# Two-layer modulated trunk with gated convolution and windowed pooling paths

A Trainium2 kernel in Tile, and a series of changes to it. Each change is traced through the code, then its result is given.

The kernel runs two layers over two token blocks of 1024, in three windows of working pools (`t`, `r`, `l`, `w`, `v`) beside fixed `slots` and `const` tiles. TensorE multiplies float32r operands split into a high and a low part, in the three passes of `PASSES`, and part of the in-projection is done in seven products per pair of weight blocks instead of eight, through the class `Sevenths`. ScalarE makes high parts and evicts banks, VectorE makes low parts and sums, and DMAs issued from the sync and gpsimd queues move weights, activations and spilled operands through DRAM tiles such as `sums` and `yin`. The order between engines comes from tracked accesses of each tile, DRAM tiles included. A tile receives a slot of its tag at its first write and gives it up after its last access.

## The inputs

The reference program's inputs, by name, type and shape:

~~~text
x: float32 [1, 2048, 1024]
c: float32 [1, 1024]
w_ada: float32 [2, 1024, 3072]
b_ada: float32 [2, 3072]
g_pre: float32 [2, 1024]
w_in: float32 [2, 1024, 3072]
w_conv: float32 [2, 3, 512]
w_pool: float32 [2, 4, 128, 128]
pool_scale: float32 [2, 512]
w_out: float32 [2, 1024, 1024]
g_post: float32 [2, 1024]
~~~

## The kernel

This version passes the check below. Parts that the changes do not touch are left out, as marked.

~~~python
from contextlib import ExitStack, contextmanager
import concourse.bass as bass
import concourse.tile as tile
from concourse import mybir
from concourse._compat import with_exitstack
F32 = mybir.dt.float32
F32R = mybir.dt.float32r
AF = mybir.ActivationFunctionType
ALU = mybir.AluOpType
P = 128
D = 1024
T = 2048
DEPTH = 2
KT = D // P
KH = KT // 2
HS = 512
TB = 1024
NB = T // TB
NH = TB // HS
NCG = 4
WINDOWS = (2, 4, 8, 16)
HALO = 16
EPS = 1e-6
UA, BA, CA, GA, UP, GP = 0, 4, 8, 12, 16, 20
V_ADA, V_PRE, V_POST, V_CONV, V_PS, V_N = 0, 24, 32, 40, 52, 56
WARM = 6
PLAIN = 2
@with_exitstack
def trunk(ctx: ExitStack, tc: tile.TileContext, xt, c, wada, vec, rcp, win, wupt, wpool, wout, out):
    nc = tc.nc
    const = ctx.enter_context(tc.tile_pool(name="const", bufs=1))
    slots = ctx.enter_context(tc.tile_pool(name="slots", bufs=1))
    held = {}
    @contextmanager
    def working(t, r, n, w, v):
        with ExitStack() as st:
            for name, bufs in (("t", t), ("r", r), ("l", n), ("w", w), ("v", v)):
                if bufs:
                    held[name] = st.enter_context(tc.tile_pool(name=name + str(t), bufs=bufs, reuse_waits="tile"))
            yield
    dram = ctx.enter_context(tc.tile_pool(name="dram", bufs=1, space=bass.MemoryType.DRAM))
    psm = ctx.enter_context(tc.tile_pool(name="psm", bufs=6, space=bass.MemoryType.PSUM))
    psa = ctx.enter_context(tc.tile_pool(name="psa", bufs=2, space=bass.MemoryType.PSUM))
    def tmp(name, dtype=F32):
        return held["t"].tile([P, HALO + TB], dtype, tag="t", name=name)
    def half(name, dtype=F32):
        return held["r"].tile([P, HS], dtype, tag="r", name=name)
    def landing(name, dtype=F32):
        return held["l"].tile([P, HS], dtype, tag="l", name=name)
    def slot(i, shape, name, dtype=F32R):
        return slots.tile(shape, dtype, tag=f"q{i}", name=name)
    def bank(name):
        return psm.tile([P, HS], F32, tag="mm", name=name)
    def aux(name):
        return psa.tile([P, HS], F32, tag="aux", name=name)
    vecs = const.tile([P, DEPTH, V_N], F32, name="vecs")
    cb = const.tile([P, D], F32, name="cb")
    rc = const.tile([P, NCG, HALO], F32, name="rc")
    ones = const.tile([P, P], F32R, name="ones")
    onesf = const.tile([P, P], F32, name="onesf")
    nc.vector.memset(onesf, 1.0 / D)
    nc.vector.tensor_copy(ones, onesf)
    mod = const.tile([P, DEPTH, 24], F32, name="mod")
    mod2 = const.tile([P, DEPTH, 24], F32, name="mod2")
    apre = const.tile([P, DEPTH, KT], F32, name="apre")
    gg = const.tile([P, DEPTH, KT], F32, name="gg")
    hz = [const.tile([P, NCG, 2], F32, name=f"hz{l}") for l in range(DEPTH)]
    hu = [const.tile([P, NCG, HALO], F32, name=f"hu{l}") for l in range(DEPTH)]
# ... lines 69 to 71 left out
    wu = {
        (l, g): dram.tile([P, KT, P], F32, name=f"wu{l}_{g}") for l in range(DEPTH) for g in range(NCG)
    }
    x1 = [dram.tile([P, KT, TB], F32, name=f"x1_{b}") for b in range(NB)]
    yin = {(l, b): dram.tile([P, KT, TB], F32, name=f"yin{l}_{b}") for l in range(DEPTH) for b in range(NB)}
    late = [dram.tile([P, KH, 3, HS], F32, name=f"late{n}") for n in range(DEPTH * NB)]
    late4 = dram.tile([P, KH, 2, TB], F32, name="late4")
    sums = {
        (l, n): dram.tile([P, 2, 4, KH * P], F32R, name=f"sums{l}_{n}") for l in range(DEPTH) for n in range(3 * NCG)
    }
    ysp = {
        (l, b): dram.tile([P, KT, TB], F32, name=f"ysp{l}_{b}") for l in range(DEPTH) for b in range(NB)
    }
    epsc = const.tile([P, 1], F32, name="epsc")
    nc.vector.memset(epsc, EPS)
    E2, E1 = 0.7, 1.22
    class Work:
        def __init__(self):
            self.q = []
        def run(self, us):
# ... lines 92 to 101 left out
        def drain(self):
            while self.q:
                self.run(1e9)
    class Paced:
        def __init__(self, tasks, lead, turns, abreast=2):
            self.tasks, self.lead, self.turns, self.abreast = list(tasks), lead, turns, abreast
            self.left = sum(t[2] for t in self.tasks)
            self.loaded = self.begun = 0
            self.active = []
            self.credit = 0.0
        def prime(self, upto):
            while self.loaded < min(len(self.tasks), upto):
                self.tasks[self.loaded][0]()
                self.loaded += 1
# ... lines 116 to 140 left out
        def drain(self):
            self.turns = 0
            while self.active or self.begun < len(self.tasks):
                self.run()
# ... lines 145 to 150 left out
    class Weights:
        def __init__(self, src, places, raw=None):
            self.src, self.places, self.raws, self.ws = src, places, {}, {}
            self.raw = raw or (lambda: held["w"].tile([P, HS], F32, tag="w", name="raw"))
            self.loaded = self.highs = self.settled = 0
# ... lines 156 to 161 left out
        def high(self, upto):
            self.load(upto)
            while self.highs < min(upto, len(self.src)):
                m = self.highs
                self.ws[m] = slot(self.places[m % len(self.places)], [P, 2, KH, P], "ws")
                nc.scalar.copy(self.ws[m][:, 0], self.raws[m].rearrange("p (a b) -> p a b", b=P))
                self.highs += 1
        def settle(self, upto):
            us = 0
            self.high(upto)
            while self.settled < min(upto, len(self.src)):
                m = self.settled
                t, raw = self.ws[m], self.raws.pop(m).rearrange("p (a b) -> p a b", b=P)
                nc.vector.tensor_tensor(t[:, 1], raw, t[:, 0].bitcast(F32), op=ALU.subtract)
                self.settled += 1
                us += E2
            return us
    def load_first(src, dst, raw, defer, lows):
        raw = raw.rearrange("p (a b) -> p a b", b=P)
        nc.sync.dma_start(raw, src)
        def part(n):
            d, r = dst[n], raw[:, n * KH : (n + 1) * KH]
            nc.scalar.copy(d[:, 0], r)
            lows.append(lambda: nc.vector.tensor_tensor(d[:, 1], r, d[:, 0].bitcast(F32), op=ALU.subtract))
# ... lines 186 to 188 left out
    def ada_dot(l, j, w):
        return nc.vector.scalar_tensor_tensor(
            w, w, 1.0, cb, op0=ALU.mult, op1=ALU.mult, accum_out=mod[:, l, j : j + 1]
        )
# ... lines 193 to 205 left out
        def load():
            for n in range(2):
                w.append(landing("adaw"))
                nc.sync.dma_start(w[n], wada[l, j][:, n * HS : (n + 1) * HS])
# ... lines 210 to 217 left out
        def steps():
            f()
            yield us
        return (lambda: None), steps, us
    def newton(r, v, a):
        nc.vector.scalar_tensor_tensor(a, v, -0.5, r, op0=ALU.mult, op1=ALU.mult)
        nc.vector.tensor_tensor(a, a, r, op=ALU.mult)
        nc.vector.scalar_tensor_tensor(r, a, 1.5, r, op0=ALU.add, op1=ALU.mult)
# ... lines 226 to 240 left out
    def mean_split(acc):
        ah, al = half("ah", F32R), half("al", F32R)
        split(acc, ah, al, nc.scalar, nc.vector)
        return ah, al
# ... lines 245 to 258 left out
    def x_src(l, k, o, n):
        if l == 0:
            return xt[k * P : (k + 1) * P, o : o + n]
        return x1[o // TB][:, k, o % TB : o % TB + n]
    def x_pair(l, q, o, n):
        if l == 0:
            return xt[2 * q * P : 2 * (q + 1) * P, o : o + n].rearrange("(k p) t -> p k t", p=P)
        return x1[o // TB][:, 2 * q : 2 * q + 2, o % TB : o % TB + n]
    def out_dst(k, o, n, m=1):
        return out[k * P : (k + m) * P, o : o + n]
# ... lines 269 to 272 left out
        def load():
            t.append(landing("xin"))
            nc.sync.dma_start(t[0], x_src(0, k, b * TB + s * HS, HS))
# ... lines 276 to 294 left out
        def mean():
            xstat[key] = mean_mm((ah, al))
        later(5, mean)
    def x_stat_end(b, s, accs, later):
        return (lambda: None), (lambda: stat_steps(accs.pop(s), (0, b, s), later)), E2
    def prenorm_hi(hi, l, k, u, r):
        nc.vector.scalar_tensor_tensor(u, u, apre[:, l, k : k + 1], r, op0=ALU.mult, op1=ALU.mult)
        nc.scalar.activation(hi, u, AF.Identity, bias=mod[:, l, k : k + 1])
    def prenorm_lo(hi, lo, l, k, u):
        nc.vector.scalar_tensor_tensor(lo, u, mod[:, l, k : k + 1], hi.bitcast(F32), op0=ALU.add, op1=ALU.subtract)
    PASSES = ((0, 0), (0, 1), (1, 0))
# ... lines 306 to 316 left out
    def load_wpool(l):
        wp[l] = const.tile([P, NCG, P], F32, tag="wp", name="wp")
        nc.sync.dma_start(wp[l], wpool[l])
    def mix_task(l, g, n, later):
        raw = []
        def load():
            raw.append(landing("wupt"))
            nc.sync.dma_start(raw[0].rearrange("p (a b) -> p a b", b=P), wupt[l, g][:, n * KH : (n + 1) * KH])
        def steps():
            ps = aux("ps_wu")
            for k in range(KH):
                o = slice(k * P, (k + 1) * P)
                nc.tensor.matmul(ps[:, o], lhsT=raw[0][:, o], rhs=wp[l][:, g, :], start=True, stop=True)
            yield 0.6
            yield None
            t = half("wk")
            nc.scalar.copy(t, ps)
            nc.gpsimd.dma_start(wu[l, g][:, n * KH : (n + 1) * KH], t.rearrange("p (a b) -> p a b", b=P))
        return load, steps, 0.6
    PAIRS = [(kind, i) for i in range(NCG) for kind in ("P", "A", "B")]
    COL = {"ua": UA, "ba": BA, "ca": CA, "ga": GA, "up": UP, "gp": GP}
    PAIR_OF = {"A": ("ua", "ca"), "P": ("up", "gp"), "B": ("ba", "ga")}
    def w_src(l, kind, i, half=None):
        w = wu[l, i] if kind == "up" else win[l, COL[kind] + i]
        return w if half is None else w[:, half * KH : (half + 1) * KH]
    def sum_task(l, n, u, wide):
        kind, i = PAIRS[n]
        rs = []
        cols = slice(u * 2 * P, (u + 1) * 2 * P)
        pair = lambda t: t.rearrange("p (a b) -> p a b", b=2 * P)
        def load():
            if wide:
                both = tmp("raw01", F32R)
            for h in (0, 1):
                rs.append(pair(both[:, h * HS : (h + 1) * HS] if wide else landing(f"raw{h}", F32R)))
                for row in (1, 0):
                    src = w_src(l, PAIR_OF[kind][row], i)[:, h * KH + 2 * u : h * KH + 2 * u + 2]
                    nc.sync.dma_start(rs[h][:, 1 - row].bitcast(F32).rearrange("p (a b) -> p a b", b=P), src)
        def steps():
            r0, r1 = [t.bitcast(F32) for t in rs]
            x, xh = pair(half("s13", F32R)), pair(half("s13h", F32R))
            xf = x.bitcast(F32)
            tt = nc.vector.tensor_tensor
            a21, a11, a22, a12 = r0[:, 0], r0[:, 1], r1[:, 0], r1[:, 1]
            tt(xf[:, 0], a21, a22, op=ALU.add)
            tt(xf[:, 1], a11, a21, op=ALU.subtract)
            tt(r0[:, 1], xf[:, 0], a11, op=ALU.subtract)
            tt(r1[:, 1], a12, r0[:, 1], op=ALU.subtract)
            yield 4 * 0.4
            yield None
            nc.scalar.copy(xh, xf)
            for t in rs:
                nc.scalar.copy(t[:, 0], t.bitcast(F32)[:, 1])
            yield None
            tt(x, xf, xh.bitcast(F32), op=ALU.subtract)
            for t in rs:
                tt(t[:, 1], t.bitcast(F32)[:, 1], t.bitcast(F32)[:, 0], op=ALU.subtract)
            dst = sums[l, n]
            nc.gpsimd.dma_start(dst[:, 0, 0:4:2, cols].bitcast(F32), xh.bitcast(F32))
            nc.gpsimd.dma_start(dst[:, 1, 0:4:2, cols].bitcast(F32), xf)
            for m in range(2):
                nc.gpsimd.dma_start(dst[:, :, 1 + 2 * m, cols].bitcast(F32), rs[m].bitcast(F32))
            yield E2 + 0.8
        return load, steps, E2 + 2.4
    START_ORDER = [("ua", 0), ("ua", 1)] + [(kind, i) for i in range(2) for kind in ("ca", "ba", "ga")]
    START_ORDER += [(kind, i) for i in range(2) for kind in ("up", "gp")]
    START_ORDER += [(kind, i) for i in range(2, NCG) for kind in ("ua", "up", "ca", "gp", "ba", "ga")]
    IN_ORDER = [(kind, i) for i in range(NCG) for kind in ("ua", "up", "ca", "gp", "ba", "ga")]
    def windows(l, b, g, u):
# ... lines 386 to 402 left out
    def conv(l, i, t, z, o, n):
        wc = lambda j: vecs[:, l, V_CONV + j * NCG + i : V_CONV + j * NCG + i + 1]
        nc.vector.tensor_scalar(t, z[:, 2 + o : 2 + o + n], wc(2), None, op0=ALU.mult)
        yield 0.7 * n / TB
# ... lines 407 to 410 left out
    def pool_gate(l, g, pd, sg):
        nc.vector.scalar_tensor_tensor(pd, pd, vecs[:, l, V_PS + g : V_PS + g + 1], sg, op0=ALU.mult, op1=ALU.mult)
    class Later:
        def __init__(self):
            self.now, self.q = 0, []
        def __call__(self, n, f):
            self.q.append((self.now + n, f))
# ... lines 418 to 423 left out
        def flush(self):
            while self.q:
                self.tick()
    def in_phase(l, b, hrhs, tasks, later, started, yplaces, wplaces, nxt, ws=None, opening=None, some=None):
# ... lines 428 to 430 left out
        def put_y(k, t, o, n):
            if some:
                nc.gpsimd.dma_start(yin[l, b][:, k, o : o + n], t)
                return
            for h in halves(o, n):
# ... lines 436 to 449 left out
        def use_gp(g, o, n, pss):
# ... lines 451 to 456 left out
            yield E1
            yield from put_y(NCG + g, m, 0, TB)
        def use_ua(i, o, n, pss):
            if o == 0:
# ... lines 461 to 511 left out
        for part in (range(0, 3), range(3, first)) if started else ():
            ps1 = {n: bank("ps_in") for n in part} if part[0] == 0 else {}
            for n, k in [(n, k) for k in range(KT) for n in part] if ps1 else [(n, k) for n in part for k in range(KT)]:
                if n not in ps1:
                    ps1[n] = bank("ps_in")
                    work.run(5)
                if n == 4 and k == 0:
                    for _, steps, _ in mixes:
                        for _ in steps():
# ... lines 521 to 525 left out
                if k == KT - 1:
                    kind, i = order[n]
                    work.q.append(use[kind](i, HS, HS, [ps1[n]]))
                if n == 4 and k == KT - 1:
                    ws.load(2)
                if n == 5 and k == KT - 1:
                    ws.high(1)
                    ws.load(3)
# ... lines 534 to 541 left out
        for n in range(first, len(order)):
# ... lines 543 to 545 left out
            for k in range(KT):
# ... lines 547 to 553 left out
                if k % KH == 1:
                    free -= ws.settle(hh + 3)
                turn = KT * (n - first) + k
                if n == len(order) - 1 and k == 2:
                    nxt.load(1)
                if n == len(order) - 1 and k > KH:
                    if k == KH + 1:
                        nxt.high(2)
                        nxt.load(3)
                    else:
                        free -= nxt.settle(k - KH - 1)
                if opening and turn in OPENING:
                    opening(OPENING.index(turn))
                    free = 0
                free = work.run(free)
                if not opening or turn > OPENING[-1]:
                    bg.run(free + 1 if free > 0 else 0)
            work.q.append(use[kind](i, 0, TB, ps))
        work.drain()
        bg.drain()
        later.flush()
        return y
    OPENING = (0, 4, 7, 9, 11, 13)
    def in_weights(l, order, first, places):
        return Weights([w_src(l, *order[n], h) for n in range(first, len(order)) for h in range(2)], places)
    PRODUCTS = (
        ("A11", "B11"), ("S2", "T2"), ("S3", "T3"), ("S1", "T1"), ("A12", "B21"), ("A22", "T4"), ("S4", "B22"),
    )
    EARLY = ("B11", "T2", "T3", "T1")
    LATE = ("B21", "T4", "B22")
    QUARTER = {"A11": (0, 0), "A12": (0, 1), "A22": (1, 1)}
    SUM = {"S1": 0, "S2": 1, "S3": 2, "S4": 3}
    LOAD, HIGH, SETTLE = 6, 4, 3
    class Sevenths:
        def __init__(self, l, ring, pairs, made=False):
            self.l, self.ring, self.pairs, self.made = l, ring, pairs, made
            self.ops, self.raws = {}, {}
            self.nm = 7 * len(pairs)
            self.loaded = self.highs = self.settled = 0
        def place(self, m):
            self.ops[m] = slot(self.ring[m % len(self.ring)], [P, 2, KH, P], "ws")
            return self.ops[m]
        def quarter(self, n, row, part):
            kind, i = self.pairs[n]
            t = held["w"].tile([P, HS], F32, tag="w", name="raw")
            nc.sync.dma_start(t.rearrange("p (a b) -> p a b", b=P), w_src(self.l, PAIR_OF[kind][row], i, part))
            return t
        def load(self, upto):
            while self.loaded < min(upto, self.nm):
                m = self.loaded
                n, q = divmod(m, 7)
                a = PRODUCTS[q][0]
                if a in SUM and not self.made:
                    kind, i = self.pairs[n]
                    t = self.place(m)
                    nc.gpsimd.dma_start(t.rearrange("p a b c -> p a (b c)"), sums[self.l, PAIRS.index((kind, i))][:, :, SUM[a]])
                elif not self.made:
                    self.raws[m] = self.quarter(n, *QUARTER[a])
                elif q == 0:
                    self.raws[m] = self.raws[m + 1] = self.quarter(n, 0, 0)
                    self.raws[m + 2] = self.quarter(n, 1, 0)
                    self.raws[m + 5] = self.quarter(n, 1, 1)
                elif q == 4:
                    self.raws[m] = self.raws[m + 2] = self.quarter(n, 0, 1)
                self.loaded += 1
        def add(self, m):
            tt = nc.vector.tensor_tensor
            if m % 7 == 1:
                self.low(m)
                r11, r21, r22 = self.raws[m], self.raws[m + 1], self.raws[m + 4]
                s1 = self.raws[m + 2] = half("s1")
                tt(s1, r21, r22, op=ALU.add)
                tt(r21, r11, r21, op=ALU.subtract)
                tt(r11, s1, r11, op=ALU.subtract)
                self.s2 = r11
                return 3 * E2
            if m % 7 == 6:
                self.low(m - 1)
                tt(self.raws[m], self.raws[m], self.s2, op=ALU.subtract)
                return E2
            return 0
        def high(self, upto):
            self.load(upto)
            us = 0
            while self.highs < min(upto, self.nm):
                m = self.highs
                if m in self.raws:
                    if self.made:
                        us += self.add(m)
                    nc.scalar.copy(self.place(m)[:, 0], self.raws[m].rearrange("p (a b) -> p a b", b=P))
                self.highs += 1
            return us
        def low(self, upto):
            us = 0
            while self.settled < min(upto, self.nm):
                m = self.settled
                if m in self.raws:
                    t, raw = self.ops[m], self.raws.pop(m).rearrange("p (a b) -> p a b", b=P)
                    nc.vector.tensor_tensor(t[:, 1], raw, t[:, 0].bitcast(F32), op=ALU.subtract)
                    us += E2
                self.settled += 1
            return us
        def settle(self, upto):
            return self.high(upto) + self.low(upto)
    def in_seven(l, b, h, fills, opening, tasks, later, wts, closing, pairs):
        kept = {}
        ct = {}
        nm = 7 * len(pairs)
        load, high, settle, ops = wts.load, wts.high, wts.settle, wts.ops
        def put_y(k, t):
            if k == NCG - 1:
                kept[k] = t
            else:
                nc.gpsimd.dma_start(yin[l, b][:, k], t)
        lo = slice(0, HS)
        hi = slice(HS, TB)
        mult, add = ALU.mult, ALU.add
        tt = nc.vector.tensor_tensor
        def after_a(i, z, second, v, d):
            tt(second[:, hi], v, second[:, hi], op=mult)
            nc.vector.tensor_copy(hz[l][:, i, :], z[:, TB : TB + 2])
            ct[i] = tmp("cv")[:, :TB]
            yield E2 + 0.1
            yield from conv(l, i, ct[i], z, 0, TB)
        def after_b(i, t, second, v, final):
            tt(t[:, hi], v, t[:, hi], op=mult)
            yield E2
            if final:
                tt(t[:, hi], t[:, hi], second[:, hi], op=mult)
                return
            tt(t, t, second, op=mult)
            put_y(i, t)
            yield E1
        def after_p(i, u, second):
            pd = yield from windows(l, b, i, u)
            pool_gate(l, i, pd, second)
            put_y(NCG + i, pd)
            yield E1
        mix = Work()
# ... lines 693 to 702 left out
        for n, (kind, i) in enumerate(pairs):
            final = n == len(pairs) - 1
            if kind == "A":
                z = tmp("z")
# ... lines 707 to 714 left out
            for p, (_, hn) in enumerate(PRODUCTS):
# ... lines 716 to 718 left out
                for k in range(KH):
                    for wi, ri in PASSES:
                        nc.tensor.matmul(
                            ps, lhsT=ops[m][:, wi, k, :], rhs=h[hn][k][:, ri, :],
                            start=p < 4 and k == 0 and (wi, ri) == (0, 0), stop=k == KH - 1 and (wi, ri) == (1, 0),
                            skip_group_check=p > 3,
                        )
                later.tick()
                free = 2.5 - settle(m + 1 + SETTLE)
                free -= high(m + 1 + HIGH)
                if n == 0 and opening:
                    if p in (0, 1):
                        for f in fills[4 + 4 * p : 8 + 4 * p]:
# ... lines 732 to 736 left out
                    if p == 2:
                        bg.prime(1)
                if final and p == 6:
                    closing[p](kept)
                if p == 0:
                    a = ps
                    v = held["v"].tile([P, HS], F32, tag="v", name="v")
                    nc.scalar.copy(v, a)
                elif p == 1:
                    tt(v, ps, v, op=add)
                    free -= E2
                elif p == 2:
                    c = ps
                    tt(second[:, hi], c, v, op=add)
                    free -= E2
                elif p == 3:
                    d = ps
                    tt(second[:, hi], d, second[:, hi], op=add)
                    free -= E2
                elif p == 4 and kind == "P":
                    nc.scalar.copy(u[:, HALO : HALO + HS], a)
                elif p == 5:
                    tt(second[:, lo], c, v, op=add)
                    free -= E2
# ... lines 761 to 765 left out
                    if kind == "B":
# ... lines 767 to 770 left out
                        if final:
                            tt(t[:, lo], t[:, lo], second[:, lo], op=mult)
                            kept[i] = t
                elif p == 6:
                    if kind == "P":
                        tt(u[:, HALO + HS :], d, v, op=add)
# ... lines 777 to 780 left out
                    free -= E2
                at = p if final else p - 7 if n == len(pairs) - 2 else None
                if at == -1:
                    bg.drain()
                if at in closing and at < 6:
                    free -= closing[at](kept)
                free = mix.run(free)
                if (n or p > 5 or not opening) and n < len(pairs) - 1 and at != -1:
                    bg.run(max(free, 0.1))
        mix.drain()
        later.flush()
        return kept
    OUT_ORDER = [0, 4, 1, 5, 2, 6, 7, 3]
    def log_exp():
        nc.scalar.preload_act_table_set("natural_log_exp_and_others")
    def y_fills(l, b, yplaces):
        y = [[None] * NH for _ in range(KT)]
        raws = {}
        def load(k, s):
            raws[k, s] = landing("yraw")
            nc.sync.dma_start(raws[k, s], yin[l, b][:, k, s * HS : (s + 1) * HS])
        def settle(k, s, kept):
            t = y[k][s] = slot(yplaces[k][s], [P, 2, HS], "y")
            src = kept[k][:, s * HS : (s + 1) * HS] if k in kept else raws.pop((k, s))
            split(src, t[:, 0], t[:, 1], nc.scalar, nc.vector)
        return y, load, settle
    def out_phase(l, b, y, nl, nb, ws, hplaces, lplaces, nxt, both=False):
        h = {name: [None] * KH for name in EARLY + LATE}
        hp = iter(hplaces)
# ... lines 810 to 813 left out
        def place(k, name, it):
            h[name][k] = slot(next(it), [P, 2, HS], "h")
            return h[name][k]
        def settle(t, raw):
            split(raw, t[:, 0], t[:, 1], nc.scalar, nc.vector)
        def operands(k):
# ... lines 820 to 824 left out
            def steps():
# ... lines 826 to 852 left out
                yield E2
                nc.gpsimd.dma_start(spill[:, k, 0], c[:, :HS])
                nc.gpsimd.dma_start(spill[:, k, 1], a[:, :HS])
                nc.gpsimd.dma_start(spill[:, k, 2], c[:, HS:])
                for t, raw in ((t2, r2), (t3, r3)):
                    tt(t[:, 1], raw, t[:, 0].bitcast(F32), op=ALU.subtract)
# ... lines 859 to 861 left out
        def both_operands(k):
# ... lines 863 to 867 left out
            def steps():
# ... lines 869 to 885 left out
                a0, a1, c0, c1 = [u for _, u in parts]
                for dst, p, m in ((a0, a1, a0), (a1, c1, a1), (c1, c1, a0), (c0, c0, c1)):
                    tt(dst, p, m, op=ALU.subtract)
                    yield E2
                nc.gpsimd.dma_start(spill4[:, k, 0], a)
                nc.gpsimd.dma_start(spill4[:, k, 1], c)
            return load, steps, 0
        def evict(j, ps):
            for s in range(NH):
                t = half("yg")
                nc.scalar.activation(t, ps[s], AF.Copy, scale=gg[:, l, j : j + 1])
                nc.gpsimd.dma_start(ysp[l, b][:, j, s * HS : (s + 1) * HS], t)
                first = s not in accs
                if first:
                    accs[s] = half("acc")
# ... lines 901 to 945 left out
            def load():
                spare[name, k] = landing("late")
                nc.sync.dma_start(spare[name, k], src)
            def fin():
                t = h[name][k] = slot(p, [P, 2, HS], "h")
                settle(t, spare.pop((name, k)))
# ... lines 952 to 987 left out
    def finish_tasks(l, b, later):
        accs = {}
        def task(s, k):
            e = []
            def load():
                e.extend([landing("fin"), landing("fin")])
                nc.sync.dma_start(e[0], ysp[l, b][:, k, s * HS : (s + 1) * HS])
                nc.sync.dma_start(e[1], x_src(l, k, b * TB + s * HS, HS))
            def steps():
                nc.vector.tensor_tensor(e[0], e[0], ry[l, b, s], op=ALU.mult)
                yield E2
                nc.vector.tensor_tensor(e[1], e[1], e[0], op=ALU.add)
                yield E2
                if l + 1 == DEPTH:
                    nc.gpsimd.dma_start(out_dst(k, b * TB + s * HS, HS), e[1])
                    return
                nc.gpsimd.dma_start(x1[b][:, k, s * HS : (s + 1) * HS], e[1])
                first = s not in accs
                if first:
                    accs[s] = half("xacc")
                q = accs[s] if first else e[0]
                yield None
                nc.scalar.activation(q, e[1], AF.Square)
                yield None
                if not first:
                    nc.vector.tensor_tensor(accs[s], accs[s], q, op=ALU.add)
                    yield E2
                if k == KT - 1:
                    yield from stat_steps(accs.pop(s), (l + 1, b, s), later)
            return load, steps, E2 * (2 + (l + 1 < DEPTH) * ((k > 0) + (k == KT - 1)))
        return [task(s, k) for s in range(NH) for k in range(KT)]
    def out_last(l, b, y, ws, spare):
# ... lines 1020 to 1031 left out
        for part, (po, n) in enumerate(((0, HS), (HS, HS // 2), (HS + HS // 2, HS // 2))):
# ... lines 1033 to 1040 left out
            for j in range(KT):
                ps = bank("ps_out")[:, :n]
                for i, k in enumerate(OUT_ORDER if part or j == 0 else range(KT)):
# ... lines 1044 to 1052 left out
                    if part == 2 and j == KT - 1 and i == 5:
                        nc.tensor.matmul(pst, lhsT=onesf, rhs=acc, start=True, stop=False)
                if j == 0 and pending:
                    pending.pop()()
                if part == 0 and j == 3:
                    for q in range(4):
                        xs.append(slot(spare[q], [P, 2, n], "xl", F32) if q < 3 else wide("xl", n))
                        nc.sync.dma_start(xs[q], x_pair(l, q, o, n))
                if part == 2 and j == KT - 1:
                    sq = half("sq")[:, :n]
                    nc.scalar.activation(sq, ps, AF.Square)
                    nc.tensor.matmul(pst, lhsT=onesf, rhs=sq, start=False, stop=True)
                elif j == 0:
                    nc.scalar.activation(acc, ps, AF.Square)
                else:
# ... lines 1068 to 1072 left out
                else:
                    nc.scalar.activation(yg[j // 2][:, j % 2], ps, AF.Copy, scale=gg[:, l, j : j + 1])
                if part and j == 3:
                    for q in range(2):
                        t = slot(spare[(2 * (part - 1) + q) % 3], [P, KH, n], "xl", F32)
                        nc.sync.dma_start(t, x1[b][:, 4 * q : 4 * q + 4, po : po + n])
                        xs += [t[:, :2], t[:, 2:]]
            def fin(yg=yg, xs=xs, pst=pst, part=part, acc=acc, n=n, o=o):
                if part < 2:
                    nc.tensor.matmul(pst, lhsT=onesf, rhs=acc, start=True, stop=True)
                r = rsqrt_short(pst, n, half("ry")[:, :n])
                finish(yg, n, o, xs, r)
            pending.append(fin)
        pending.pop()()
    def start(l):
# ... lines 1088 to 1100 left out
        def warm(n, c=HS):
            ps = aux("ps_warm")
            for _ in range(n):
                nc.tensor.matmul(ps[:, :c], lhsT=onesf, rhs=wt[:, :c], start=True, stop=True)
        def squares(s, i):
            for k in range(4 * i, 4 * i + 4):
                sqs[s].append((landing if s and i else half)("sq"))
                nc.scalar.activation(sqs[s][k], xk(s, k), AF.Square)
        def square_sums(s, i):
# ... lines 1110 to 1124 left out
        def ada_first(k, w, n):
            ada_dot(l, (KT + k, k)[n], w[n])
# ... lines 1127 to 1133 left out
        def load_group(n):
            kind, i = START_ORDER[n]
            wt_ = lambda: tmp("w3", F32R)[:, :D].rearrange("p (a b c) -> p a b c", b=KH, c=P)
            place = ((32, 33), (34, None), (None, None), (20, 21), (28, 29), (22, 23), (30, 31))[n]
            dst = [wt_() if q is None else slot(q, [P, 2, KH, P], "w4") for q in place]
            raw = slot((18, 19, 26, 27)[n - 2], [P, D], "raw", F32) if 2 <= n < 6 else tmp("raw")[:, :D]
            return load_first(win[l, COL[kind] + i], dst, raw, defer, lows)
        def h_hi(s, k, r):
            hb[s][k] = slot(hplace(s, k), [P, 2, HS], "h")
            prenorm_hi(hrhs(k, 0, s), l, k, xk(s, k), r)
        def h_lo(s, k):
            prenorm_lo(hrhs(k, 0, s), hrhs(k, 1, s), l, k, xk(s, k))
# ... lines 1146 to 1154 left out
        for i, t in enumerate(cs):
            nc.scalar.activation(t, t, AF.Silu)
            ps = bank("ps_c")
            nc.tensor.matmul(ps, lhsT=wt[:1, :P], rhs=t, start=True, stop=True)
            nc.vector.tensor_copy(cb[:, i * HS : (i + 1) * HS], ps)
        nc.scalar.preload_act_table_set("natural_log_exp_and_others")
# ... lines 1161 to 1167 left out
        b1 = const.tile([P, KT], F32, name="b1")
# ... lines 1169 to 1175 left out
        def h0_mm(gs, k, passes):
            for g in gs:
                mm_k(wss[g], [pss[g]], lambda k, ri, s_: hrhs(k, ri, 0), k, k == 0, k == KT - 1, passes, PASSES[1])
# ... lines 1179 to 1233 left out
    PLACED = [(k, n) for k in OUT_ORDER for n in range(NH)]
    E = mybir.EngineType
# ... lines 1236 to 1238 left out
    hplaces = list(range(16))
    units = [(n, u) for n in range(3 * NCG) for u in range(2)]
    mine = lambda kinds: [(n, u) for n, u in units if PAIRS[n][0] in kinds]
    def out_weights(l, places, raw=None):
        return Weights([wout[l, j][:, n * KH : (n + 1) * KH] for j in range(KT) for n in range(2)], places, raw)
    turned = lambda places, n: places[n % 3 :] + places[: n % 3]
    def between(many, few):
        r, n = [], len(few)
        for i, t in enumerate(many):
            r.append(t)
            r += few[i * n // len(many) : (i + 1) * n // len(many)]
        return r
    with working(9, 4, 4, 3, 0):
        with tc.manual_schedule(engines={E.DVE, E.PE, E.Activation}):
            hrhs, started = start(0)
        with tc.manual_schedule():
            later = Later()
            accs = {}
            tasks = [mix_task(0, g, n, later) for g in range(1, NCG) for n in range(2)]
            rest = [x_stat_task(1, s, k, accs) for s in range(NH) for k in range(KT)]
            made = [sum_task(1, n, u, True) for n, u in mine("AB")]
            tasks += between(between(rest, [ada_task(0, 2 * KT + k) for k in range(KT)]), made[:10])
            tasks += [call_task(lambda: ada_fin(0, 2, 0, KT), 0.3)]
            tasks += [x_stat_end(1, s, accs, later) for s in range(NH)]
            tasks += between([ada_task(1, j) for j in list(range(8, 16)) + list(range(8))], made[10:])
            tasks += [call_task(lambda: (ada_fin(1, 1, 0, KT), ada_fin(1, 0, 0, KT)), 0.5)]
            tasks += [call_task(lambda: load_wpool(1), 0.1)]
            ws = out_weights(0, turned(wplaces, 34))
            y = in_phase(0, 0, hrhs, tasks, later, started, yplaces, wplaces, ws)
    def block_end(l, b, hp, ring, pairs, last, sets):
        nu = 7 * len(pairs)
        after = [ring[(nu + m) % len(ring)] for m in range(len(ring))]
        places = [hp[name, k] for name in EARLY for k in range(KH)]
        late_places = [hp[name, k] for name in LATE for k in range(KH)]
        d = dict(zip(PLACED, places))
        yplaces = [[d[k, m] for m in range(NH)] for k in range(KT)]
        y, y_load, y_settle = y_fills(l, b, yplaces)
        ws = out_weights(l, after + late_places[:9] if last else after[:3])
        inner = [(k, m) for k, m in PLACED if k != NCG - 1]
        cut = [sum(sets[:i]) for i in range(len(sets) + 1)]
        part = lambda i: inner[cut[i - 1] : cut[i]] if 0 < i < len(cut) else []
        def close(p):
            def f(kept):
                if p == 6:
                    ws.settle(3)
                    y_settle(NCG - 1, 0, kept)
                for q in part(p):
                    y_settle(*q, kept)
                for q in part(p + 2):
                    y_load(*q)
                if p == 2:
                    ws.load(2)
                if p == 4:
                    ws.load(3)
                return 2.1 * (p > 0) + (ws.settle(p - 2) if p in (3, 4) else 0)
            return f
        closing = {p: close(p) for p in range(-1, 7)}
        def done(kept):
            y_settle(NCG - 1, 1, kept)
            return y, [p for two in yplaces for p in two], after[:3], late_places + after[3:], late_places[9:]
        return ws, closing, done
    with working(5, 6, 5, 6, 2), tc.manual_schedule():
        plain = [(kind, i) for kind, i in IN_ORDER if i < PLAIN]
        pairs = [(kind, i) for kind, i in PAIRS if i >= PLAIN]
        first = in_weights(0, plain, 0, turned(ws.places, 16))
        h, fills, opening, hrhs = out_phase(0, 0, y, 0, 1, ws, hplaces, yorder, first, True)
        ring = first.places + hplaces[8 : 8 + KH]
        wts = Sevenths(0, ring, pairs, True)
        later = Later()
        mixes = [mix_task(1, g, n, later) for g in range(NCG) for n in range(2)]
        fins = finish_tasks(0, 0, later)
        sums_ = [sum_task(1, n, u, False) for n, u in mine("P")]
        tasks = between(fills, mixes) + between(fins, sums_)
        in_phase(0, 1, hrhs, tasks, later, None, None, first.places, wts, first, opening, plain)
        hp = {}
        for k in range(KH):
            hp["B11", k], hp["B21", k], hp["B22", k] = hplaces[k], hplaces[KH + k], hplaces[12 + k]
        it = iter(yorder)
        for name in ("T2", "T3", "T1", "T4"):
            for k in range(KH):
                hp[name, k] = next(it)
        ws, closing, done = block_end(0, 1, hp, ring, pairs, False, (3, 2, 3, 2, 2, 2))
        kept = in_seven(0, 1, h, [], None, [], later, wts, closing, pairs)
        y, yorder, wplaces, hplaces, _ = done(kept)
    with working(5, 8, 6, 3, 2), tc.manual_schedule():
        for n, (l, b) in enumerate(blocks[2:], 2):
            lplaces = yorder[4:]
            ring = wplaces[1:] + yorder[:4] + wplaces[:1]
            wts = Sevenths(l, ring, PAIRS)
            h, fills, opening, _ = out_phase(*blocks[n - 1], y, l, b, ws, hplaces, lplaces, wts)
            hp = {}
            it = iter(hplaces)
            for k in range(KH):
                for name in ("B11", "T1", "T3", "T2"):
                    hp[name, k] = next(it)
            it = iter(lplaces)
            for name in LATE:
                for k in range(KH):
                    hp[name, k] = next(it)
            later = Later()
            tasks = finish_tasks(*blocks[n - 1], later)
            if (l, b) == (1, 0):
                tasks = between(tasks, [ada_task(1, 2 * KT + k) for k in range(KT)])
                tasks += [call_task(lambda: ada_fin(1, 2, 0, KT), 0.3)]
            last = n + 1 == len(blocks)
            ws, closing, done = block_end(l, b, hp, ring, PAIRS, last, (3, 3, 3, 3, 2, 0))
            kept = in_seven(l, b, h, fills, opening, tasks, later, wts, closing, PAIRS)
            y, yorder, wplaces, hplaces, spare = done(kept)
            if last:
                out_last(l, b, y, ws, spare)
def kernel(**inputs):
    import numpy as np
    import concourse.bacc as bacc
    from concourse.bass_utils import run_bass_kernel_spmd
    a = {k: np.asarray(v) for k, v in inputs.items()}
    def cols(v, n):
        return v.reshape(DEPTH, n, P).transpose(2, 0, 1)
    rcp = np.stack([1.0 / np.minimum(np.arange(1, HALO + 1), w) for w in WINDOWS]).astype(np.float32)
    arrays = {
        "xt": a["x"][0].T,
        "c": a["c"][0],
        "wada": a["w_ada"].transpose(0, 2, 1).reshape(DEPTH, 24, P, D),
        "vec": np.concatenate(
            [
# ... lines 1363 to 1365 left out
                cols(a["w_conv"], 12),
                cols(a["pool_scale"], NCG),
            ],
            axis=2,
        ),
        "rcp": np.broadcast_to(rcp, (P, NCG, HALO)),
        "win": a["w_in"].reshape(DEPTH, KT, P, 24, P).transpose(0, 3, 2, 1, 4),
        "wupt": a["w_in"][:, :, UP * P : GP * P].reshape(DEPTH, KT, P, NCG, P).transpose(0, 3, 4, 1, 2),
        "wpool": a["w_pool"].transpose(0, 2, 1, 3),
        "wout": a["w_out"].reshape(DEPTH, KT, P, KT, P).transpose(0, 3, 2, 1, 4),
    }
    arrays = {k: np.ascontiguousarray(v) for k, v in arrays.items()}
    nc = bacc.Bacc("TRN2", target_bir_lowering=False, num_devices=1)
    args = [nc.dram_tensor(k, v.shape, F32, kind="ExternalInput").ap() for k, v in arrays.items()]
    args.append(nc.dram_tensor("yt", (D, T), F32, kind="ExternalOutput").ap())
    with tile.TileContext(nc) as tc:
        trunk(tc, *args)
    r = run_bass_kernel_spmd(nc, [arrays], core_ids=[0])
    return np.ascontiguousarray(r.results[0]["yt"].T)[None]
~~~

## The check

Each version is built for the chip and then run in the instruction-level simulator with its race detector on. The run must end, and the outputs must be finite and agree with the reference within bounds. A version can fail by a data race (a PSUM bank conflict among them), a semaphore race, a deadlock, NaN or inf, wrong values, a read of memory that it has not written, or a refusal by the build. The simulator fills memory that was never written with NaN and refuses most reads of bytes that still belong to an earlier tile. Tile gives a tile its slot at its first write; tiles of one tag take their slots in the order in which the code first writes them, while other ready work may be reordered; a deadlock over slots is found when the kernel is built.

## Change 1, to the kernel above

This one passes the check and is taken as given; some later changes start from it.

~~~diff
--- before.py
+++ after.py
@@ -584,9 +584,11 @@
     QUARTER = {"A11": (0, 0), "A12": (0, 1), "A22": (1, 1)}
     SUM = {"S1": 0, "S2": 1, "S3": 2, "S4": 3}
     LOAD, HIGH, SETTLE = 6, 4, 3
+    SPOT = [("P", i) for i in range(1, NCG)]
     class Sevenths:
-        def __init__(self, l, ring, pairs, made=False):
-            self.l, self.ring, self.pairs, self.made = l, ring, pairs, made
+        def __init__(self, l, ring, pairs, made, keep=False):
+            self.l, self.ring, self.pairs, self.made = l, ring, pairs, [p in made for p in pairs]
+            self.keep = keep
             self.ops, self.raws = {}, {}
             self.nm = 7 * len(pairs)
             self.loaded = self.highs = self.settled = 0
@@ -651,8 +653,14 @@
                     t, raw = self.ops[m], self.raws.pop(m).rearrange("p (a b) -> p a b", b=P)
                     nc.vector.tensor_tensor(t[:, 1], raw, t[:, 0].bitcast(F32), op=ALU.subtract)
                     us += E2
+                    self.store(m, t)
                 self.settled += 1
             return us
+        def store(self, m, t):
+            n, a = m // 7, PRODUCTS[m % 7][0]
+            if self.keep and a in SUM:
+                dst = sums[self.l, PAIRS.index(self.pairs[n])][:, :, SUM[a]]
+                nc.gpsimd.dma_start(dst, t.rearrange("p a b c -> p a (b c)"))
         def settle(self, upto):
             return self.high(upto) + self.low(upto)
     def in_seven(l, b, h, fills, opening, tasks, later, wts, closing, pairs):
@@ -1303,7 +1311,7 @@
         first = in_weights(0, plain, 0, turned(ws.places, 16))
         h, fills, opening, hrhs = out_phase(0, 0, y, 0, 1, ws, hplaces, yorder, first, True)
         ring = first.places + hplaces[8 : 8 + KH]
-        wts = Sevenths(0, ring, pairs, True)
+        wts = Sevenths(0, ring, pairs, pairs)
         later = Later()
         mixes = [mix_task(1, g, n, later) for g in range(NCG) for n in range(2)]
         fins = finish_tasks(0, 0, later)
@@ -1320,11 +1328,11 @@
         ws, closing, done = block_end(0, 1, hp, ring, pairs, False, (3, 2, 3, 2, 2, 2))
         kept = in_seven(0, 1, h, [], None, [], later, wts, closing, pairs)
         y, yorder, wplaces, hplaces, _ = done(kept)
-    with working(5, 8, 6, 3, 2), tc.manual_schedule():
+    with working(5, 7, 5, 5, 2), tc.manual_schedule():
         for n, (l, b) in enumerate(blocks[2:], 2):
             lplaces = yorder[4:]
             ring = wplaces[1:] + yorder[:4] + wplaces[:1]
-            wts = Sevenths(l, ring, PAIRS)
+            wts = Sevenths(l, ring, PAIRS, SPOT if b == 0 else (), b == 0)
             h, fills, opening, _ = out_phase(*blocks[n - 1], y, l, b, ws, hplaces, lplaces, wts)
             hp = {}
             it = iter(hplaces)
~~~

## Change 2, on top of change 1

~~~diff
--- before.py
+++ after.py
@@ -586,9 +586,8 @@
     LOAD, HIGH, SETTLE = 6, 4, 3
     SPOT = [("P", i) for i in range(1, NCG)]
     class Sevenths:
-        def __init__(self, l, ring, pairs, made, keep=False):
+        def __init__(self, l, ring, pairs, made):
             self.l, self.ring, self.pairs, self.made = l, ring, pairs, [p in made for p in pairs]
-            self.keep = keep
             self.ops, self.raws = {}, {}
             self.nm = 7 * len(pairs)
             self.loaded = self.highs = self.settled = 0
@@ -605,11 +604,11 @@
                 m = self.loaded
                 n, q = divmod(m, 7)
                 a = PRODUCTS[q][0]
-                if a in SUM and not self.made:
+                if a in SUM and not self.made[n]:
                     kind, i = self.pairs[n]
                     t = self.place(m)
                     nc.gpsimd.dma_start(t.rearrange("p a b c -> p a (b c)"), sums[self.l, PAIRS.index((kind, i))][:, :, SUM[a]])
-                elif not self.made:
+                elif not self.made[n]:
                     self.raws[m] = self.quarter(n, *QUARTER[a])
                 elif q == 0:
                     self.raws[m] = self.raws[m + 1] = self.quarter(n, 0, 0)
@@ -640,7 +639,7 @@
             while self.highs < min(upto, self.nm):
                 m = self.highs
                 if m in self.raws:
-                    if self.made:
+                    if self.made[m // 7]:
                         us += self.add(m)
                     nc.scalar.copy(self.place(m)[:, 0], self.raws[m].rearrange("p (a b) -> p a b", b=P))
                 self.highs += 1
@@ -653,14 +652,8 @@
                     t, raw = self.ops[m], self.raws.pop(m).rearrange("p (a b) -> p a b", b=P)
                     nc.vector.tensor_tensor(t[:, 1], raw, t[:, 0].bitcast(F32), op=ALU.subtract)
                     us += E2
-                    self.store(m, t)
                 self.settled += 1
             return us
-        def store(self, m, t):
-            n, a = m // 7, PRODUCTS[m % 7][0]
-            if self.keep and a in SUM:
-                dst = sums[self.l, PAIRS.index(self.pairs[n])][:, :, SUM[a]]
-                nc.gpsimd.dma_start(dst, t.rearrange("p a b c -> p a (b c)"))
         def settle(self, upto):
             return self.high(upto) + self.low(upto)
     def in_seven(l, b, h, fills, opening, tasks, later, wts, closing, pairs):
@@ -1315,7 +1308,7 @@
         later = Later()
         mixes = [mix_task(1, g, n, later) for g in range(NCG) for n in range(2)]
         fins = finish_tasks(0, 0, later)
-        sums_ = [sum_task(1, n, u, False) for n, u in mine("P")]
+        sums_ = [sum_task(1, n, u, False) for n, u in mine("P") if PAIRS[n] not in SPOT]
         tasks = between(fills, mixes) + between(fins, sums_)
         in_phase(0, 1, hrhs, tasks, later, None, None, first.places, wts, first, opening, plain)
         hp = {}
@@ -1332,7 +1325,7 @@
         for n, (l, b) in enumerate(blocks[2:], 2):
             lplaces = yorder[4:]
             ring = wplaces[1:] + yorder[:4] + wplaces[:1]
-            wts = Sevenths(l, ring, PAIRS, SPOT if b == 0 else (), b == 0)
+            wts = Sevenths(l, ring, PAIRS, SPOT)
             h, fills, opening, _ = out_phase(*blocks[n - 1], y, l, b, ws, hplaces, lplaces, wts)
             hp = {}
             it = iter(hplaces)
~~~

The change removes `keep` and `store`, tests `self.made` per pair, drops the `SPOT` pairs from `sums_`, and passes `SPOT` to `Sevenths` for both blocks of the last window. Two things are to be checked: whether no `load` reads a `sums` entry that no `sum_task` wrote, and whether five `w` and seven `r` tiles suffice where pairs formed by `add` meet pairs loaded from `sums`.

`SPOT` names P 1 to P 3, so `self.made[n]` is False for nine of the twelve `PAIRS`, and `load` reads `sums` for those nine. The eight A and B pairs are written by `[sum_task(1, n, u, True) for n, u in mine("AB")]`, whose `made[:10]` and `made[10:]` both enter `tasks`. P 0 is written by `sums_`. Each pair has units 0 and 1, and each unit writes its 256 of 512 columns of all four sums, high and low. The reads wait for those DMAs through the tracked `sums` tile. For the `SPOT` pairs `load` fetches quarters and `high` calls `add`.

A `SPOT` pair takes four `w` tiles. The A pair behind it asks for one tile each for A11, A12 and A22; with A11 (as `self.s2`), A22 and A12 left over, its first makes four of five. Any later first write waits for a `low`, or for `add` at q 6, neither of which reads the waiting tile. `s1` now takes an `r` tile in three pairs instead of twelve, and `r` stays at seven.

Verdict: it passes the check.

Result: the version passed the check.

## Change 3, on top of change 1

~~~diff
--- before.py
+++ after.py
@@ -605,11 +605,11 @@
                 m = self.loaded
                 n, q = divmod(m, 7)
                 a = PRODUCTS[q][0]
-                if a in SUM and not self.made:
+                if a in SUM and not self.made[n]:
                     kind, i = self.pairs[n]
                     t = self.place(m)
                     nc.gpsimd.dma_start(t.rearrange("p a b c -> p a (b c)"), sums[self.l, PAIRS.index((kind, i))][:, :, SUM[a]])
-                elif not self.made:
+                elif not self.made[n]:
                     self.raws[m] = self.quarter(n, *QUARTER[a])
                 elif q == 0:
                     self.raws[m] = self.raws[m + 1] = self.quarter(n, 0, 0)
@@ -640,7 +640,7 @@
             while self.highs < min(upto, self.nm):
                 m = self.highs
                 if m in self.raws:
-                    if self.made:
+                    if self.made[m // 7]:
                         us += self.add(m)
                     nc.scalar.copy(self.place(m)[:, 0], self.raws[m].rearrange("p (a b) -> p a b", b=P))
                 self.highs += 1
@@ -1315,7 +1315,7 @@
         later = Later()
         mixes = [mix_task(1, g, n, later) for g in range(NCG) for n in range(2)]
         fins = finish_tasks(0, 0, later)
-        sums_ = [sum_task(1, n, u, False) for n, u in mine("P")]
+        sums_ = [sum_task(1, n, u, False) for n, u in mine("P") if PAIRS[n] not in SPOT]
         tasks = between(fills, mixes) + between(fins, sums_)
         in_phase(0, 1, hrhs, tasks, later, None, None, first.places, wts, first, opening, plain)
         hp = {}
@@ -1328,7 +1328,7 @@
         ws, closing, done = block_end(0, 1, hp, ring, pairs, False, (3, 2, 3, 2, 2, 2))
         kept = in_seven(0, 1, h, [], None, [], later, wts, closing, pairs)
         y, yorder, wplaces, hplaces, _ = done(kept)
-    with working(5, 7, 5, 5, 2), tc.manual_schedule():
+    with working(5, 8, 6, 3, 2), tc.manual_schedule():
         for n, (l, b) in enumerate(blocks[2:], 2):
             lplaces = yorder[4:]
             ring = wplaces[1:] + yorder[:4] + wplaces[:1]
~~~

The change tests `self.made` per pair, drops the `SPOT` pairs from `sums_`, and sets the last window back to `working(5, 8, 6, 3, 2)`. Two things are to be checked: whether three `w` tiles suffice for the quarters a `SPOT` pair holds until `add` and `low` finish with them, and whether `store` fills every `SPOT` entry of `sums` before `load` reads it at `b == 1`.

`settle(m + 1 + SETTLE)` stands before `high(m + 1 + HIGH)`, with 3 and 4. When `high` reaches a product of a `SPOT` pair, none of which stands first in `PAIRS`, `low` has therefore been issued for every product before it. A `SPOT` pair fills three `w` slots with A11, A21 and A22, and A12 is the fourth. `high` first reads A12 at q 4, behind `low` of q 2, the last reader of A21. That `low` needs nothing of A12, so A12 takes the slot of A21. The next pair's A11 is first read behind `low` of q 6, when all four tiles are done. Three slots close no circle, and `r` and `l` only grow.

At `b == 0` `keep` is True. The `self.raws` of a `SPOT` pair include q 1, 2, 3 and 6, so `store` writes S2, S3, S1 and S4, all four entries, after both halves of `t` exist. At `b == 1` `made` is `()` and `load` reads them. The access is tracked, so the read waits for the completion semaphore, the order that the Trainium skill's page "DMA: Bandwidth & Descriptors" asks for between dependent DMAs.

Verdict: it passes the check.

Result: the version passed the check.

## Change 4, on top of change 3

~~~diff
--- before.py
+++ after.py
@@ -609,7 +609,7 @@
                     kind, i = self.pairs[n]
                     t = self.place(m)
                     nc.gpsimd.dma_start(t.rearrange("p a b c -> p a (b c)"), sums[self.l, PAIRS.index((kind, i))][:, :, SUM[a]])
-                elif not self.made[n]:
+                elif not self.made:
                     self.raws[m] = self.quarter(n, *QUARTER[a])
                 elif q == 0:
                     self.raws[m] = self.raws[m + 1] = self.quarter(n, 0, 0)
@@ -1305,7 +1305,7 @@
             y_settle(NCG - 1, 1, kept)
             return y, [p for two in yplaces for p in two], after[:3], late_places + after[3:], late_places[9:]
         return ws, closing, done
-    with working(5, 6, 5, 6, 2), tc.manual_schedule():
+    with working(5, 6, 6, 5, 2), tc.manual_schedule():
         plain = [(kind, i) for kind, i in IN_ORDER if i < PLAIN]
         pairs = [(kind, i) for kind, i in PAIRS if i >= PLAIN]
         first = in_weights(0, plain, 0, turned(ws.places, 16))
@@ -1328,7 +1328,7 @@
         ws, closing, done = block_end(0, 1, hp, ring, pairs, False, (3, 2, 3, 2, 2, 2))
         kept = in_seven(0, 1, h, [], None, [], later, wts, closing, pairs)
         y, yorder, wplaces, hplaces, _ = done(kept)
-    with working(5, 8, 6, 3, 2), tc.manual_schedule():
+    with working(5, 7, 5, 5, 2), tc.manual_schedule():
         for n, (l, b) in enumerate(blocks[2:], 2):
             lplaces = yorder[4:]
             ring = wplaces[1:] + yorder[:4] + wplaces[:1]
~~~

The change makes the second branch of `load` test the whole list `self.made` rather than `self.made[n]`, and resizes the pools of the middle and last windows. Two things are to be checked: whether a pair with `made[n]` False gets entries in `self.raws` for A11, A12 and A22 only, and whether the new `r`, `l` and `w` counts leave a slot for every first write.

In the last window `self.made` has twelve entries, so `elif not self.made:` is never true, even at `b == 1` where every entry is False. A pair with `self.made[n]` False therefore reaches `elif q == 0` and `elif q == 4`. These set `self.raws` at q 0 and 1 to A11, at q 2 to A21, at q 5 to A22, and at q 4 and 6 to A12: six entries instead of three.

At q 1 the first branch of `load` also brings S2 from `sums` into `self.ops[m]`. Then `high` finds m in `self.raws`, skips `add` because `self.made[m // 7]` is False, calls `self.place(m)` again and copies A11 into the new tile; `low` completes it. In the same way S3 becomes A21 and S4 becomes A12. Only S1, absent from `self.raws`, keeps its sum.

The pool counts settle when a tile gets its slot, not what it holds. The matmuls take `ops[m]`, so three of seven products have the wrong operand in nine pairs at `b == 0` and in twelve at `b == 1`. The output is wrong.

Verdict: it gives wrong values.

Result: the version gave wrong values.

~~~text
output 0 (1, 2048, 1024): relative error 9.341e-01 (under 2e-2 is asked for); farthest at (0, 1966, 453): -6.1240692138671875 for 33.222774505615234
~~~
